# Separate early buffer for three FFN weight slabs, reassigned gate PSUM bank, TensorE warm-up, and key transposes moved inside a projection slab

A Trainium2 kernel in raw Bass, reviewed for correctness before it was run.

## The reference

~~~python
import math
import jax, jax.numpy as jnp
from jax import lax
import numpy as np
D_MODEL = 1024
BATCH = 1
SEQ = 512
DEPTH = 1
HEAD_DIM = 64
FOX_HEADS = 8
SWA_Q_HEADS = 8
SWA_KV_HEADS = 2
SWA_GROUP = SWA_Q_HEADS // SWA_KV_HEADS
WINDOW = 128
Q_BLOCK = 128
ROPE_THETA = 10000.0
D_FF = -(-8 * D_MODEL // (3 * 256)) * 256
DEEPNORM_ALPHA = (2 * DEPTH) ** 0.25
DEEPNORM_BETA = (8 * DEPTH) ** -0.25
LN_EPS = 1e-5
FOX_W = FOX_HEADS * HEAD_DIM
SWA_QW = SWA_Q_HEADS * HEAD_DIM
SWA_KVW = SWA_KV_HEADS * HEAD_DIM
IN_COLS = 3 * FOX_W + FOX_HEADS + SWA_QW + 2 * SWA_KVW + 2 * D_MODEL
kernel_name = "fox_swa_sink_gated_hybrid_deepnorm"
def layer_norm(x, g, b):
    xf = x.astype(jnp.float32)
    mu = jnp.mean(xf, axis=-1, keepdims=True)
    var = jnp.mean(jnp.square(xf - mu), axis=-1, keepdims=True)
    y = (xf - mu) * lax.rsqrt(var + LN_EPS)
    return (y * g.astype(jnp.float32) + b.astype(jnp.float32)).astype(x.dtype)
def apply_rope(x, pos):
    half = x.shape[-1] // 2
    inv_freq = ROPE_THETA ** (-jnp.arange(0, half, dtype=jnp.float32) / half)
    ang = pos[:, None] * inv_freq[None, :]
    cos = jnp.cos(ang)[None, :, None, :]
    sin = jnp.sin(ang)[None, :, None, :]
    xf = x.astype(jnp.float32)
    x1, x2 = xf[..., :half], xf[..., half:]
    out = jnp.concatenate([x1 * cos - x2 * sin, x2 * cos + x1 * sin], axis=-1)
    return out.astype(x.dtype)
def forgetting_attention(q, k, v, log_f):
    B, S, H, dh = q.shape
    nb = S // Q_BLOCK
    scale = 1.0 / math.sqrt(dh)
    c = jnp.cumsum(log_f, axis=1)
    cT = jnp.transpose(c, (0, 2, 1))
    qb = jnp.transpose(q.reshape(B, nb, Q_BLOCK, H, dh), (1, 0, 2, 3, 4))
    cb = jnp.transpose(c.reshape(B, nb, Q_BLOCK, H), (1, 0, 3, 2))
    kpos = jnp.arange(S)
    def one_block(args):
        qi, ci, i = args
        s = jnp.einsum('bqhd,bkhd->bhqk', qi, k, preferred_element_type=jnp.float32) * scale
        bias = ci[..., :, None] - cT[:, :, None, :]
        qpos = i * Q_BLOCK + jnp.arange(Q_BLOCK)
        mask = kpos[None, :] <= qpos[:, None]
        logits = jnp.where(mask[None, None], s + bias, -jnp.inf)
        p = jax.nn.softmax(logits, axis=-1)
        return jnp.einsum('bhqk,bkhd->bqhd', p.astype(v.dtype), v)
    out = lax.map(one_block, (qb, cb, jnp.arange(nb)))
    return jnp.transpose(out, (1, 0, 2, 3, 4)).reshape(B, S, H, dh)
def sliding_window_sink_attention(q, k, v, sinks):
    B, S, Hq, dh = q.shape
    W = WINDOW
    nb = S // W
    scale = 1.0 / math.sqrt(dh)
    qb = q.reshape(B, nb, W, SWA_KV_HEADS, SWA_GROUP, dh)
    def banded(t):
        tb = t.reshape(B, nb, W, SWA_KV_HEADS, dh)
        prev = jnp.concatenate([jnp.zeros_like(tb[:, :1]), tb[:, :-1]], axis=1)
        return jnp.concatenate([prev, tb], axis=2)
    kk, vv = banded(k), banded(v)
    s = jnp.einsum('bnqhgd,bnkhd->bnhgqk', qb, kk, preferred_element_type=jnp.float32) * scale
    i = jnp.arange(W)[:, None]
    j = jnp.arange(2 * W)[None, :]
    diff = W + i - j
    key_abs = jnp.arange(nb)[:, None, None] * W + j[None] - W
    mask = (diff >= 0)[None] & (diff < WINDOW)[None] & (key_abs >= 0)
    s = jnp.where(mask[None, :, None, None], s, -jnp.inf)
    sink = sinks.astype(jnp.float32).reshape(SWA_KV_HEADS, SWA_GROUP)[None, None, :, :, None, None]
    m = jnp.maximum(jnp.max(s, axis=-1, keepdims=True), sink)
    e = jnp.exp(s - m)
    denom = jnp.sum(e, axis=-1, keepdims=True) + jnp.exp(sink - m)
    p = e / denom
    out = jnp.einsum('bnhgqk,bnkhd->bnqhgd', p.astype(v.dtype), vv)
    return out.reshape(B, S, Hq, dh)
def hybrid_mixer(x, w_in, b_forget, attn_sinks, w_o_fox, w_o_swa, w_out):
    B, S, _ = x.shape
    proj = jnp.einsum('bsd,dc->bsc', x, w_in)
    sizes = [FOX_W, FOX_W, FOX_W, FOX_HEADS, SWA_QW, SWA_KVW, SWA_KVW, D_MODEL, D_MODEL]
    idx = list(np.cumsum(sizes)[:-1])
    q_f, k_f, v_f, f_logit, q_s, k_s, v_s, g_f, g_s = jnp.split(proj, idx, axis=-1)
    log_f = jax.nn.log_sigmoid((f_logit + b_forget).astype(jnp.float32))
    o_f = forgetting_attention(q_f.reshape(B, S, FOX_HEADS, HEAD_DIM),
                               k_f.reshape(B, S, FOX_HEADS, HEAD_DIM),
                               v_f.reshape(B, S, FOX_HEADS, HEAD_DIM), log_f)
    o_f = jnp.einsum('bsc,cd->bsd', o_f.reshape(B, S, FOX_W), w_o_fox)
    pos = jnp.arange(S, dtype=jnp.float32)
    qs = apply_rope(q_s.reshape(B, S, SWA_Q_HEADS, HEAD_DIM), pos)
    ks = apply_rope(k_s.reshape(B, S, SWA_KV_HEADS, HEAD_DIM), pos)
    o_s = sliding_window_sink_attention(qs, ks, v_s.reshape(B, S, SWA_KV_HEADS, HEAD_DIM), attn_sinks)
    o_s = jnp.einsum('bsc,cd->bsd', o_s.reshape(B, S, SWA_QW), w_o_swa)
    merged = jax.nn.sigmoid(g_f) * o_f + jax.nn.sigmoid(g_s) * o_s
    return jnp.einsum('bsd,de->bse', merged, w_out)
def swiglu_ffn(x, w_gate, w_up, w_down):
    h = jax.nn.silu(jnp.einsum('bsd,df->bsf', x, w_gate)) * jnp.einsum('bsd,df->bsf', x, w_up)
    return jnp.einsum('bsf,fd->bsd', h, w_down)
def setup_inputs(seed: int = 0) -> dict:
    key = jax.random.key(seed)
    ks = jax.random.split(key, 16)
    L = DEPTH
    nrm = jax.random.normal
    x = nrm(ks[0], (BATCH, SEQ, D_MODEL), jnp.float32)
    col_scale = jnp.concatenate([
        jnp.ones((2 * FOX_W,), jnp.float32),
        jnp.full((FOX_W,), DEEPNORM_BETA, jnp.float32),
        jnp.ones((FOX_HEADS + SWA_QW + SWA_KVW,), jnp.float32),
        jnp.full((SWA_KVW,), DEEPNORM_BETA, jnp.float32),
        jnp.ones((2 * D_MODEL,), jnp.float32)])
    w_in = nrm(ks[1], (L, D_MODEL, IN_COLS), jnp.float32) * (D_MODEL ** -0.5) * col_scale
    b_forget = 1.0 + 0.1 * nrm(ks[2], (L, FOX_HEADS), jnp.float32)
    attn_sinks = 0.5 * nrm(ks[3], (L, SWA_Q_HEADS), jnp.float32)
    w_o_fox = nrm(ks[4], (L, FOX_W, D_MODEL), jnp.float32) * (FOX_W ** -0.5)
    w_o_swa = nrm(ks[5], (L, SWA_QW, D_MODEL), jnp.float32) * (SWA_QW ** -0.5)
    w_out = nrm(ks[6], (L, D_MODEL, D_MODEL), jnp.float32) * (D_MODEL ** -0.5) * DEEPNORM_BETA
    ln1_g = 1.0 + 0.02 * nrm(ks[7], (L, D_MODEL), jnp.float32)
    ln1_b = 0.02 * nrm(ks[8], (L, D_MODEL), jnp.float32)
    w_gate = nrm(ks[9], (L, D_MODEL, D_FF), jnp.float32) * (D_MODEL ** -0.5)
    w_up = nrm(ks[10], (L, D_MODEL, D_FF), jnp.float32) * (D_MODEL ** -0.5)
    w_down = nrm(ks[11], (L, D_FF, D_MODEL), jnp.float32) * (D_FF ** -0.5) * DEEPNORM_BETA
    ln2_g = 1.0 + 0.02 * nrm(ks[12], (L, D_MODEL), jnp.float32)
    ln2_b = 0.02 * nrm(ks[13], (L, D_MODEL), jnp.float32)
    return {"x": x, "w_in": w_in, "b_forget": b_forget, "attn_sinks": attn_sinks,
            "w_o_fox": w_o_fox, "w_o_swa": w_o_swa, "w_out": w_out,
            "ln1_g": ln1_g, "ln1_b": ln1_b, "w_gate": w_gate, "w_up": w_up,
            "w_down": w_down, "ln2_g": ln2_g, "ln2_b": ln2_b}
def reference(x, w_in, b_forget, attn_sinks, w_o_fox, w_o_swa, w_out,
              ln1_g, ln1_b, w_gate, w_up, w_down, ln2_g, ln2_b):
    h = x
    for l in range(DEPTH):
        mix = hybrid_mixer(h, w_in[l], b_forget[l], attn_sinks[l], w_o_fox[l], w_o_swa[l], w_out[l])
        h = layer_norm(DEEPNORM_ALPHA * h + mix, ln1_g[l], ln1_b[l])
        ff = swiglu_ffn(h, w_gate[l], w_up[l], w_down[l])
        h = layer_norm(DEEPNORM_ALPHA * h + ff, ln2_g[l], ln2_b[l])
    return h
_drawn_inputs = setup_inputs
def setup_inputs(seed=0):
    import zlib
    import numpy as np
    out = dict(_drawn_inputs(seed))
    spreads = {}
    factors = {'b_forget': 64.0,
     'attn_sinks': 31.676,
     'ln1_g': 2.756,
     'ln1_b': 2.87,
     'ln2_g': 8.362,
     'ln2_b': 7.942}
    for name, (base, spread) in spreads.items():
        noise = np.random.default_rng([zlib.crc32(name.encode()), seed]).standard_normal(out[name].shape)
        drawn = base * np.exp(spread * noise) if base else spread * noise
        out[name] = __import__('jax').numpy.asarray(drawn.astype(out[name].dtype))
    for name, factor in factors.items():
        out[name] = (out[name] * factor).astype(out[name].dtype)
    return out
~~~

## The kernel before

This version passed the check below.

Parts that the change does not touch are left out, as marked.

~~~python
from contextlib import ExitStack
import numpy as np
import concourse.bass as bass
from concourse import mybir
ALU = mybir.AluOpType
ACT = mybir.ActivationFunctionType
F32 = mybir.dt.float32
F32R = mybir.dt.float32r
BF16 = mybir.dt.bfloat16
AX_X = mybir.AxisListType.X
P = 128
SEQ = 512
D = 1024
D_FF = 2816
HD = 64
HEADS = 8
FOX_W = HEADS * HD
KV_W = 2 * HD
ALPHA = 2.0 ** 0.25
LN_EPS = 1e-5
SCALE = 1.0 / HD ** 0.5
NEG = -1.0e30
TB = SEQ // P
KC = D // P
FT = D_FF // P
N_QS = (0, 1, 4, 5)
N_VK = (2, 3)
N_QF = 6
N_KF = 10
N_V = 14
N_G = 18
N_WO = 34
N_WOUT = 42
N_FF = 50
N_DN = N_FF + 2 * FT
SLABS = N_DN + FT
VK_W = 2 * KV_W + HEADS
FIRST = 4
RAW = 2
SPL = 4
AHEAD = SPL - 1
PART = (slice(0, D // 2), slice(D // 2, D))
LAST_LN = 2 * TB - 1
N_CUM = 16
WOUT_TAIL = 4
DN_TAIL = 4
ROPE_BANKS = (7, 0, 6, 5)
VK_BANKS = slice(1, 5)
K_BANK = 7
POOL_LO = (*range(10, 17), *range(N_FF, N_FF + 3))
UNITS = 16
V_BANKS = (2, 3, 4, 7)
WOUT_BANKS = ((6, 7), (0, 1), (2, 3), (4, 5))
DN_BANKS = ((2, 3), (4, 5), (6, 7), (0, 1))
FF_BANKS = ((6, 7), (0, 1))
O_BANK = 1
C_BANK = 0
def unit_step(a):
    return 6 + a if a < 8 else 19 + a - 8
def units_at(n, stage):
    return [a for a in range(UNITS) if unit_step(a) + stage == n]
def proj_bank(n):
    if n in N_QS:
        return ROPE_BANKS[N_QS.index(n)]
    if n < N_V:
        return 0 if n % 2 else 7
    return 1 if n >= 30 and n % 2 == 0 else 0
def score_regions(a):
    if a < 8:
        return [(2, 0, 128, 0, 0), (2, 128, 256, 0, 128), (3, 0, 256, 1, 384), (3, 256, 256, 2, 640)]
    return [(2, 0, 128, 0, 0), (3, 0, 256, 0, 128), (2, 128, 384, 0, 384), (4, 0, 512, 0, 768)]
def key_regions(a):
    if a < 8:
        return [(0, 256), (256, 256), (512, 256), (768, 128)]
    return [(0, 512), (512, 384), (1024, 256), (896, 128)]
def pt_parts(a):
    return [(5, 512), (6, 384)] if a < 8 else [(5, 512), (6, 512), (7, 256)]
def probT_parts_before(a):
    return sum(len(pt_parts(b)) for b in range(a))
def half(g):
    return slice(g * HD, (g + 1) * HD)
def unit_place(a):
    u = a % 8
    return u // 2, u % 2
def program(nc, xT, x, slabs, vk_slabs, rope, rope_tok, sel, b_forget, sinks, ln1_g, ln1_b, ln2_g, ln2_b, out):
    ctx = ExitStack()
    with ctx:
        base = -(-nc.sbuf_base // 64) * 64
        def at(name, kb, shape, dt=F32):
            return nc.alloc_sbuf_tensor_at(name, shape, dt, offset=base + int(kb * 1024))
        def sem(name):
            return ctx.enter_context(nc.semaphore(name))
# ... lines 93 to 109 left out
        hTh = at("hTh", 32, [P, KC, SEQ], F32R)
        hTl = at("hTl", 48, [P, KC, SEQ], F32R)
        kh_f = at("kh_f", 64, [P, HEADS, SEQ], F32R)
        kl_f = at("kl_f", 80, [P, 4, SEQ], F32R)
        q_f = at("q_f", 88, [P, HEADS, SEQ], F32R)
        v_f = at("v_f", 104, [P, TB, HEADS, 2 * HD], F32R)
        o_f = at("o_f", 88, [P, 4, 2, SEQ], F32R)
        o_s = at("o_s", 120, [P, 4, 2, SEQ], F32R)
        res = at("res", 64, [P, TB, D])
        ln1p = at("ln1p", 80, [P, 2, D])
        ffT = at("ffT", 88, [P, FT, SEQ])
        first_raw = at("first_raw", 104, [P, FIRST, KC // 2 * VK_W])
        k_rot = at("k_rot", 136, [P, TB, 2, 2, HD // 2])
        k_sin = at("k_sin", 138, [P, TB, 2, 2, HD // 2])
        cs_tok = at("cs_tok", 140, [P, TB, 2, HD // 2])
        prob = at("prob", 136, [P, 1280])
        pth = at("pth", 141, [P, 1280], F32R)
        ptl = at("ptl", 146, [P, 1280], F32R)
        mt1 = at("mt1", 136, [P, SEQ])
        mt2 = at("mt2", 138, [P, SEQ])
        mg = at("mg", 140, [P, 2, SEQ])
        raw = at("raw", 151, [P, RAW * D])
        sh = at("sh", 159, [P, SPL * D + 64], F32R)
        sl = at("sl", 175.25, [P, SPL * D + 64], F32R)
        cs = at("cs", 191.5, [P, 2, SEQ])
        bias_r = at("bias_r", 191.5, [32, SEQ], F32R)
        bias_l32 = at("bias_l32", 193.5, [32, SEQ])
        tri = at("tri", 195.5, [P, P])
        ones = at("ones", 196, [P, P])
        stack = at("stack", 196.5, [P, TB, 64])
        bias_l = at("bias_l", 195.5, [32, 2, SEQ], F32R)
        ident = at("ident", 199.5, [P, P])
        ident_b = at("ident_b", 200, [P, P], BF16)
        mask_b = at("mask_b", 200.25, [P, 2 * P], BF16)
        o_low = at("o_low", 200.75, [P, SEQ])
        o_sum = at("o_sum", 202.75, [P, SEQ])
        sel_sb = at("sel_sb", 204.75, [32, HEADS])
        bf_sb = at("bf_sb", 204.8125, [P, HEADS])
        sink_sb = at("sink_sb", 204.875, [P, HEADS])
        fg = at("fg", 205, [P, 10, TB * HEADS])
        c_hi = at("c_hi", 206.25, [P, TB * HEADS], F32R)
        nmax = at("nmax", 206.375, [P, 2, 4])
        smax = at("smax", 206.4375, [P, 2, 4])
        den = at("den", 206.5, [P, 2, 4])
        esink = at("esink", 206.5625, [P, 2, 4])
        rden = at("rden", 206.625, [P, 2, 4])
        stats = at("stats", 206.6875, [P, 2, 12])
        mv = at("mv", 206.8125, [P, 2, 2])
        rstd = at("rstd", 206.84375, [P, 2, 4])
        eps_sb = at("eps_sb", 206.90625, [P, 1])
        warm = at("warm", 206.9375, [P, 1])
        ps = ctx.enter_context(nc.psum_tensor("ps", [P, 8, 512], F32))
        x_landed = [sem(f"x_landed{c}") for c in range(KC)]
        part_landed = [sem(f"part_landed{k}") for k in range(4)]
        part_hi = sem("part_hi")
        part_lo = sem("part_lo")
        first_landed = {n: sem(f"first_landed{n}") for n in range(2, FIRST)}
        slab_landed = [sem(f"slab_landed{r}") for r in range(RAW)]
        cs_landed = sem("cs_landed")
        cs_tok_landed = sem("cs_tok_landed")
        small_landed = sem("small_landed")
        res_landed = sem("res_landed")
        ln2_landed = sem("ln2_landed")
        consts_made = sem("consts_made")
        x_hi = sem("x_hi")
        x_lo = sem("x_lo")
        hi_ready = sem("hi_ready")
        lo_ready = sem("lo_ready")
        slab_done = sem("slab_done")
        rope_rot = sem("rope_rot")
        rope_cos = sem("rope_cos")
        rope_sin = sem("rope_sin")
        rope_sum = sem("rope_sum")
        rope_hi = sem("rope_hi")
        rope_done = sem("rope_done")
        k_part = sem("k_part")
        k_rotated = sem("k_rotated")
        kT_done = sem("kT_done")
        kT_hi = sem("kT_hi")
        ks_taken = sem("ks_taken")
        vs_hi = sem("vs_hi")
        vs_taken = sem("vs_taken")
# ... lines 192 to 229 left out
        ln_rstd = sem("ln_rstd")
        ln_centred = sem("ln_centred")
        ln_scaled = sem("ln_scaled")
        ln_left = sem("ln_left")
        ln_right = sem("ln_right")
        hT_done = sem("hT_done")
        hT_hi = sem("hT_hi")
        hT_ready = sem("hT_ready")
        silu_done = sem("silu_done")
        ff_done = sem("ff_done")
        a_hi = sem("a_hi")
        a_lo = sem("a_lo")
        out_landed = sem("out_landed")
        def slot(ring, n, width=D):
            start = slot_start(n)
            return ring[:, start:start + width]
        def slot_start(n):
            return 2 * D + KC // 2 * VK_W if n == N_VK[1] else n % SPL * D
        def raw_of(n):
            if n < FIRST:
                return first_raw[:, n, 0:width_of(n)]
            return raw[:, (n % RAW) * D:(n % RAW + 1) * D]
        def landed_count(n):
            return 16 * ((n - FIRST) // RAW + 1)
        def width_of(n):
            return KC // 2 * VK_W if n in N_VK else D
        block = ctx.enter_context(nc.Block())
        @block.sync
        def _(sp):
            def load(n):
                if n < FIRST:
                    src = vk_slabs[n - N_VK[0]]
                    sp.dma_start(first_raw[:, n, 0:width_of(n)], src).then_inc(first_landed[n], 16)
                else:
                    sp.dma_start(raw[:, (n % RAW) * D:(n % RAW + 1) * D], slabs[n - 2])\
                        .then_inc(slab_landed[n % RAW], 16)
            for c in range(KC):
                sp.dma_start(x_raw[:, c, :], xT[c]).then_inc(x_landed[c], 16)
                if c < 2:
                    sp.dma_start(first_raw[:, 0, PART[c]], slabs[0][:, PART[c]]).then_inc(part_landed[c], 16)
            for q in range(2):
                sp.dma_start(first_raw[:, 1, PART[q]], slabs[1][:, PART[q]]).then_inc(part_landed[2 + q], 16)
            sp.dma_start(cs[:, :, :], rope).then_inc(cs_landed, 16)
            for n in range(2, FIRST + RAW):
                load(n)
                if n == 2:
                    sp.dma_start(cs_tok[:, :, :, :], rope_tok).then_inc(cs_tok_landed, 16)
            with sp.Fori(0, (SLABS - FIRST - RAW) // RAW) as i:
                for r in range(RAW):
                    n = FIRST + RAW + r
                    sp.wait_ge(lo_ready, i * RAW + (n - RAW + 1))
                    sp.dma_start(raw[:, (n % RAW) * D:(n % RAW + 1) * D],
                                 slabs[bass.ds(i * RAW + (n - 2), 1)].rearrange("a p n -> (a p) n"))\
                        .then_inc(slab_landed[n % RAW], 16)
            for t in range(TB):
                for half in range(2):
                    sp.wait_ge((ln_left, ln_right)[half], TB + t + 1)
                    cols = slice(512 * half, 512 * half + 512)
                    sp.dma_start(out[t * P:(t + 1) * P, cols], res[:, t, cols]).then_inc(out_landed, 16)
            sp.wait_ge(out_landed, 16 * 2 * TB)
        @block.gpsimd
        def _(pool):
            pool.memset(ident[:, :], 0.0).then_inc(consts_made, 1)
            pool.memset(ones[:, :], 1.0).then_inc(consts_made, 1)
            pool.memset(mask_b[:, :], 0.0).then_inc(consts_made, 1)
            pool.memset(stack[:, :, :], 1.0).then_inc(consts_made, 1)
            pool.wait_ge(consts_made, 4)
            pool.affine_select(out=ident[:, :], in_=ident[:, :], compare_op=ALU.not_equal, fill=1.0,
                               base=0, pattern=[[-1, P]], channel_multiplier=1).then_inc(consts_made, 1)
            pool.affine_select(out=tri[:, :], in_=ones[:, :], compare_op=ALU.is_ge, fill=0.0,
                               base=0, pattern=[[1, P]], channel_multiplier=-1).then_inc(consts_made, 1)
            pool.affine_select(out=mask_b[:, 0:P], in_=mask_b[:, 0:P], compare_op=ALU.is_gt, fill=NEG,
                               base=0, pattern=[[1, P]], channel_multiplier=-1).then_inc(consts_made, 1)
            pool.affine_select(out=mask_b[:, P:2 * P], in_=mask_b[:, P:2 * P], compare_op=ALU.is_ge, fill=NEG,
                               base=0, pattern=[[-1, P]], channel_multiplier=1).then_inc(consts_made, 1)
            pool.wait_ge(consts_made, 8)
            pool.tensor_copy(ident_b[:, :], ident[:, :]).then_inc(consts_made, 1)
            pool.memset(eps_sb[:, :], LN_EPS).then_inc(consts_made, 1)
            pool.wait_ge(x_landed[KC - 1], 16)
            pool.dma_start(sel_sb[:, :], sel).then_inc(small_landed, 16)
# ... lines 310 to 318 left out
            def slab_lo(n):
                pool.wait_ge(hi_ready, n + 1)
                pool.wait_ge(lo_ready, n)
                pool.tensor_tensor(slot(sl, n), raw_of(n), slot(sh, n).bitcast(F32), ALU.subtract)\
                    .then_inc(lo_ready, 1)
            for n in POOL_LO:
                if n < N_FF:
                    slab_lo(n)
            pool.wait_ge(pv_done, UNITS)
            pool.dma_start(res[:, :, :], x.rearrange("(t p) d -> p t d", p=P)).then_inc(res_landed, 16)
            pool.dma_start(ln1p[:, 0, :], ln1_g.partition_broadcast(P)).then_inc(res_landed, 16)
# ... lines 330 to 346 left out
            for k in range(TB):
                reciprocal_root(k)
                if k == 0:
                    pool.wait_ge(res_landed, 48)
                right_half(k)
                if k == TB - 2:
                    for n in POOL_LO:
                        if n >= N_FF:
                            slab_lo(n)
            pool.wait_ge(slab_done, N_FF)
            pool.dma_start(ln2p[:, 0, :], ln2_g.partition_broadcast(P)).then_inc(ln2_landed, 16)
            pool.dma_start(ln2p[:, 1, :], ln2_b.partition_broadcast(P)).then_inc(ln2_landed, 16)
            for k in range(TB, 2 * TB):
                reciprocal_root(k)
                if k == TB:
                    pool.wait_ge(ln2_landed, 32)
                if k != LAST_LN:
                    right_half(k)
        @block.scalar
        def _(act):
            def slab_hi(n):
                if n < FIRST:
                    act.wait_ge(first_landed[n], 16)
                else:
                    act.wait_ge(slab_landed[n % RAW], landed_count(n))
                    act.wait_ge(slab_done, n - SPL + 1)
                act.activation(slot(sh, n, width_of(n)), raw_of(n), ACT.Copy).then_inc(hi_ready, 1)
            def rope_rotate(n, k):
                b = proj_bank(n)
                act.wait_ge(slab_done, n + 1)
                act.wait_ge(rope_cos, k + 1)
                if k:
                    act.wait_ge(rope_sin, k)
                else:
                    act.wait_ge(x_lo, KC)
                for q in range(4):
                    last = act.activation(rope2[32 * (q ^ 1):32 * (q ^ 1) + 32, :], ps[32 * q:32 * q + 32, b, :],
                                          ACT.Copy, scale=SCALE)
                last.then_inc(rope_rot, 1)
            def rope_split(n, k):
                act.wait_ge(rope_sum, k + 1)
                for g in range(2):
                    last = act.activation(q_s[half(g), 2 * k + g, :], rope1[k % 2][half(g), :], ACT.Copy)
                last.then_inc(rope_hi, 1)
            def keys_hi():
# ... lines 392 to 396 left out
            def take(n):
                b = proj_bank(n)
                if n == N_VK[1]:
                    act.wait_ge(slab_done, n + 1)
                    act.wait_ge(k_part, 2)
                    act.activation(v_s[:, :, :, 0:HD],
                                   ps[:, VK_BANKS, 0:KV_W].rearrange("p t (g d) -> p t g d", g=2),
                                   ACT.Copy).then_inc(vs_hi, 1)
                elif N_QF <= n < N_KF:
                    act.wait_ge(slab_done, n + 1)
                    for g in range(2):
                        last = act.activation(q_f[half(g), 2 * (n - N_QF) + g, :], ps[half(g), b, :], ACT.Copy,
                                              scale=SCALE)
                    last.then_inc(qk_hi, 1)
                elif N_KF <= n < N_V:
                    act.wait_ge(slab_done, n + 1)
                    for g in range(2):
                        for dst in range(2):
                            last = act.activation(kh_f[half(dst), 2 * (n - N_KF) + g, :], ps[half(g), b, :], ACT.Copy)
                    last.then_inc(qk_hi, 1)
                elif n == N_G - 1:
                    act.wait_ge(slab_done, n + 1)
                    for t in range(TB):
                        act.activation(v_f[:, t, :, 0:HD], ps[:, V_BANKS[t], :].rearrange("p (h d) -> p h d", d=HD),
                                       ACT.Copy).then_inc(v_hi, 1)
                elif N_G <= n < N_WO:
                    act.wait_ge(slab_done, n + 1)
                    m, w = (n - N_G) // 2, (n - N_G) % 2
                    act.activation(gates[:, m, w, :], ps[:, b, :], ACT.Copy).then_inc(gate_taken, 1)
            def exps(a):
# ... lines 427 to 436 left out
                for i, (bank, col, w, _, off) in enumerate(score_regions(a)):
                    last = act.activation(prob[:, off:off + w], ps[:, bank, col:col + w], ACT.Exp,
                                          bias=nmax[:, b, i:i + 1], accum_out=den[:, b, i:i + 1])
                last.then_inc(exp_done, 1)
            def take_probT(a):
                act.wait_ge(probT_done, a + 1)
# ... lines 443 to 457 left out
            def rstd_root(k):
                act.wait_ge(ln_var, k + 1)
                if k == 0:
                    act.wait_ge(consts_made, 10)
                act.activation(rstd[:, k % 2, 1:2], mv[:, k % 2, 1:2], ACT.Sqrt, bias=eps_sb[:, :]).then_inc(ln_root, 1)
            def scale_right(k):
# ... lines 464 to 473 left out
            def part_of_slab_hi(n, q):
                act.wait_ge(part_landed[2 * n + q], 16)
                act.activation(slot(sh, n)[:, PART[q]], raw_of(n)[:, PART[q]], ACT.Copy)\
                    .then_inc(hi_ready if q else part_hi, 1)
            for c in range(KC):
                act.wait_ge(x_landed[c], 16)
# ... lines 480 to 486 left out
            def exp_table():
                act.activation(warm[:, :], eps_sb[:, :], ACT.Exp)
            act.wait_ge(consts_made, 10)
            exp_table()
            for n in range(1, N_WOUT + KC - WOUT_TAIL + 1):
# ... lines 492 to 538 left out
            def silu(f):
                act.wait_ge(slab_done, N_FF + 2 * f + 1)
                act.activation(sg[:, f % 2, :], ps[:, FF_BANKS[f % 2][0], :], ACT.Silu).then_inc(silu_done, 1)
            for r in range(4):
# ... lines 543 to 548 left out
            with act.Fori(1, FT // 2) as i:
                for r in range(4):
                    m = N_FF + r + AHEAD + 1
                    if r % 2:
                        fi = r // 2
                        act.wait_ge(slab_done, i * 4 + (N_FF + r))
                        act.wait_ge(ff_done, i * 2 + (fi - 1))
                        act.activation(sg[:, fi, :], ps[:, FF_BANKS[fi][0], :], ACT.Silu).then_inc(silu_done, 1)
                    act.wait_ge(slab_landed[m % RAW], i * (16 * 4 // RAW) + landed_count(m))
                    act.wait_ge(slab_done, i * 4 + (m - SPL + 1))
                    act.activation(slot(sh, m), raw_of(m), ACT.Copy).then_inc(hi_ready, 1)
            def down_step(i, r, slab, split):
                m = N_DN + r + AHEAD + 1
                if split:
                    act.wait_ge(slab_done, i * 4 + (N_DN + r - 1))
                    act.wait_ge(ff_done, i * 4 + (r + 3))
                    s = (r + 2) % SPL
                    act.activation(ah[:, s:s + 1, :], ffT[:, bass.ds(i * 4 + (r + 2), 1), :], ACT.Copy)\
                        .then_inc(a_hi, 1)
                if slab:
                    act.wait_ge(slab_landed[m % RAW], i * (16 * 4 // RAW) + landed_count(m))
                    act.wait_ge(slab_done, i * 4 + (m - SPL + 1))
                    act.activation(slot(sh, m), raw_of(m), ACT.Copy).then_inc(hi_ready, 1)
            with act.Fori(0, 4) as i:
# ... lines 573 to 581 left out
        def _(dve):
            def slab_lo(n):
                dve.wait_ge(hi_ready, n + 1)
                if n - 1 in POOL_LO:
                    dve.wait_ge(lo_ready, n)
                w = width_of(n)
                dve.tensor_tensor(slot(sl, n, w), raw_of(n), slot(sh, n, w).bitcast(F32),
                                  ALU.subtract).then_inc(lo_ready, 1)
            def low(dst, src, hi):
                return dve.tensor_tensor(dst, src, hi.bitcast(F32), ALU.subtract)
            def rope_cosine(n, k):
                dve.wait_ge(slab_done, n + 1)
                if k == 0:
                    dve.wait_ge(cs_landed, 16)
# ... lines 596 to 611 left out
            def rotate_keys():
# ... lines 613 to 620 left out
                for h in range(2):
                    dve.tensor_tensor(k_rot[:, :, :, h, :], k_rot[:, :, :, h, :], k_sin[:, :, :, h, :],
                                      ALU.add if h else ALU.subtract).then_inc(k_rotated, 1)
            def keys_low():
                dve.wait_ge(kT_hi, 1)
# ... lines 626 to 657 left out
            def forget_logits():
                dve.wait_ge(slab_done, N_VK[1] + 1)
                dve.wait_ge(small_landed, 48)
                logit = ps[:, VK_BANKS, 2 * KV_W:VK_W]
# ... lines 662 to 677 left out
            def bias_stacks():
# ... lines 679 to 682 left out
                fg_step(dve.tensor_tensor(c_lo, c_sb, c_hi[:, :].bitcast(F32), ALU.subtract))
                dve.wait_ge(consts_made, 4)
                th = lambda ap: ap.rearrange("p (t h) -> p t h", t=TB)
                fg_step(dve.tensor_scalar(stack[:, :, 0:8], th(c_hi[:, :].bitcast(F32)), -1.0, None, ALU.mult))
# ... lines 687 to 717 left out
            def normalise(a):
                b = a % 2
                dve.wait_ge(exp_done, a + 1)
                if a < 8:
                    dve.tensor_tensor(den[:, b, :], den[:, b, :], esink[:, b, :], ALU.add).then_inc(den_part, 1)
# ... lines 723 to 749 left out
            def merge(m):
                b = 2 + 2 * (m % 2)
                dve.wait_ge(slab_done, N_WO + m + 1)
                dve.wait_ge(gate_sig, m + 1)
                if m >= 1:
# ... lines 755 to 762 left out
            def merge_low(m):
                dve.wait_ge(merge_hi, m + 1)
                dve.tensor_tensor(ml[:, m, :], mg[:, m % 2, :], mh[:, m, :].bitcast(F32), ALU.subtract)\
                    .then_inc(merge_lo, 1)
            steps = [0]
            def signal(ins):
# ... lines 769 to 771 left out
            def layer_norm(k):
# ... lines 773 to 783 left out
                def residual(q):
                    if k == TB - 1:
                        dve.wait_ge(slab_done, N_FF)
                    else:
                        dve.wait_ge(block_done, 2 * (k - (k >= TB)) + q + 1)
# ... lines 789 to 817 left out
                for q in range(2 if k == LAST_LN else 1):
# ... lines 819 to 821 left out
                    dve.scalar_tensor_tensor(out=r, in0=r, scalar=rstd[:, s, 3:4], in1=params[:, 1, cols[q]],
                                             op0=ALU.mult, op1=ALU.add).then_inc(ln_right if q else ln_left, 1)
            def h_lo(t):
                tok = slice(t * P, (t + 1) * P)
# ... lines 826 to 830 left out
            def part_of_slab_lo(n, q):
                dve.wait_ge(hi_ready if q else part_hi, n + 1)
                low(slot(sl, n)[:, PART[q]], raw_of(n)[:, PART[q]], slot(sh, n)[:, PART[q]])\
                    .then_inc(lo_ready if q else part_lo, 1)
            for c in range(KC):
                dve.wait_ge(x_hi, c + 1)
# ... lines 837 to 889 left out
            def hidden(f):
                dve.wait_ge(silu_done, f + 1)
                dve.wait_ge(slab_done, N_FF + 2 * f + 2)
                dve.tensor_tensor(ffT[:, f, :], sg[:, f, :], ps[:, FF_BANKS[f][1], :], ALU.mult).then_inc(ff_done, 1)
            for r in range(4):
# ... lines 895 to 900 left out
            with dve.Fori(1, FT // 2) as i:
                for r in range(4):
                    m = N_FF + r + AHEAD + 1
                    if r % 2:
                        fi = r // 2
                        dve.wait_ge(silu_done, i * 2 + (fi + 1))
                        dve.wait_ge(slab_done, i * 4 + (N_FF + r + 1))
                        dve.tensor_tensor(ffT[:, bass.ds(i * 2 + fi, 1), :], sg[:, fi:fi + 1, :],
                                          ps[:, FF_BANKS[fi][1]:FF_BANKS[fi][1] + 1, :], ALU.mult)\
                            .then_inc(ff_done, 1)
                    dve.wait_ge(hi_ready, i * 4 + (m + 1))
                    low(slot(sl, m), raw_of(m), slot(sh, m)).then_inc(lo_ready, 1)
            def down_step(i, r, slab, split):
                m = N_DN + r + AHEAD + 1
# ... lines 915 to 919 left out
                if slab:
                    dve.wait_ge(hi_ready, i * 4 + (m + 1))
                    low(slot(sl, m), raw_of(m), slot(sh, m)).then_inc(lo_ready, 1)
            with dve.Fori(0, 4) as i:
                for r in range(4):
# ... lines 925 to 930 left out
        def _(pe):
# ... lines 932 to 938 left out
            def scores(a):
# ... lines 940 to 944 left out
                if a == 0:
                    pe.wait_ge(vs_taken, 1)
                    pe.wait_ge(ks_taken, 1)
                    pe.wait_ge(consts_made, 9)
                elif a == 8:
                    pe.wait_ge(v_taken, TB)
                    pe.wait_ge(qk_taken, 8)
                else:
                    pe.wait_ge(exp_done, a)
                if a < 8:
                    pe.wait_ge(rope_done, 1 + j)
# ... lines 956 to 973 left out
                last.then_inc(scores_done, 1)
            def turn_keys():
                pe.wait_ge(k_rotated, 2)
                pe.wait_ge(rope_rot, 1)
                pe.wait_ge(consts_made, 9)
                for t in range(TB):
                    last = pe.transpose(ps[:, K_BANK, t * P:(t + 1) * P],
# ... lines 981 to 1014 left out
                    for s in range(t):
                        pe.matmul(dst, ones[:, :], lf[:, s * HEADS:(s + 1) * HEADS], start=(s == 0), stop=False)
                    last = pe.matmul(dst, tri[:, :], lf[:, t * HEADS:(t + 1) * HEADS], start=(t == 0), stop=True)
                last.then_inc(cum_done, 1)
            def stacks():
                pe.wait_ge(fg_dve, 18)
                for t in range(TB):
                    last = pe.transpose(ps[0:64, C_BANK, t * P:(t + 1) * P], stack[:, t, :], ident[:, :])
                last.then_inc(stackT_done, 1)
            def bank_free(n):
                if n == 6:
                    pe.wait_ge(ks_taken, 1)
                elif n == 7:
                    pe.wait_ge(rope_rot, 2)
                elif 8 <= n < N_V:
                    pe.wait_ge(qk_taken, n - 7)
                elif n == N_V:
                    pe.wait_ge(exp_done, 8)
                    pe.wait_ge(qk_taken, 7)
                elif n == N_G:
                    pe.wait_ge(bias_ready, 2)
                elif N_G < n < 30:
                    pe.wait_ge(gate_taken, n - N_G)
                elif n == 30:
                    pe.wait_ge(o_sum_done, UNITS)
                elif n < N_WO and n > 30:
                    pe.wait_ge(gate_taken, n - N_G - 1)
                elif n in (N_WO, N_WO + 1):
                    pe.wait_ge(exp_done, UNITS)
                    pe.wait_ge(probT_taken, UNITS)
                elif N_WO + 2 <= n < N_WOUT:
                    pe.wait_ge(merge_taken, n - N_WO - 1)
            def slab(n, between):
                if n >= 2:
                    pe.wait_ge(lo_ready, n + 1)
                bank_free(n)
                b = proj_bank(n)
                if n in N_VK:
                    for t in range(TB):
                        dst = ps[:, VK_BANKS.start + t, 0:VK_W]
                        for i in range(KC // 2):
                            c = KC // 2 * (n - N_VK[0]) + i
                            tok = slice(t * P, (t + 1) * P)
                            last = mm3(dst, xh[:, c, tok], xl[:, c, tok], *cut(n, i * VK_W, (i + 1) * VK_W),
                                       start=(c == 0), stop=(c == KC - 1))
                elif N_V <= n < N_G:
                    for t in range(TB):
# ... lines 1062 to 1068 left out
                elif n < N_WO:
                    for c in range(KC):
                        if n < 2 and c == 0:
                            pe.wait_ge(part_lo, n + 1)
                        if n < 2 and c == KC // 2:
                            pe.wait_ge(lo_ready, n + 1)
                        if n == 0:
                            pe.wait_ge(x_lo, c + 1)
                        if c == 2:
                            between()
                        last = mm3(ps[:, b, :], *cut(n, c * P, (c + 1) * P), xh[:, c, :], xl[:, c, :],
                                   start=(c == 0), stop=(c == KC - 1))
                else:
                    pe.wait_ge(o_lo, UNITS)
                    b = 2 + 2 * (n % 2)
                    for c in range(8):
                        o = o_f[:, c, :, :] if c < 4 else o_s[:, c - 4, :, :]
                        last = mm3(ps[:, b + c // 4, :], *cut(n, c * P, (c + 1) * P), o[:, 0, :], o[:, 1, :],
                                   start=(c % 4 == 0), stop=(c % 4 == 3))
                last.then_inc(slab_done, 1)
            def rows(n, c, lhs, bank, q, t, start, stop):
                return mm3(ps[:, bank, :], *lhs(c, t), *cut(n, 512 * q, 512 * q + 512), start=start, stop=stop)
            def merged(c, t):
                return mh[:, c, t * P:(t + 1) * P], ml[:, c, t * P:(t + 1) * P]
            def turn(n):
                for a in units_at(n, 1):
                    transposes(a)
            for n in range(N_WOUT):
                for a in units_at(n, 0):
                    scores(a)
                for a in units_at(n, 2):
                    values(a)
                if n == N_QS[-1]:
                    turn_keys()
                if n == N_CUM:
                    cumulative()
                if n == N_CUM + 1:
                    stacks()
                slab(n, lambda: turn(n))
            def by_blocks(n0, first, count, lhs, banks, slab_wait, hook, signal_slabs):
                end = first + count - 1
                for t in range(TB):
                    slabwise = t == 0 or (signal_slabs and t == TB - 1)
                    order = [(c, q) for c in range(first, end + 1) for q in range(2)]
                    if not slabwise:
                        order.sort(key=lambda cq: (cq[1], cq[0]))
                    for c, q in order:
                        if t == 0 and q == 0:
                            slab_wait(c)
                        if q == 0:
                            hook(t, c)
                        last = rows(n0 + c, c, lhs, banks[t][q], q, t, start=False, stop=(c == end))
                        if signal_slabs and t == TB - 1:
                            if q == 1:
                                last.then_inc(slab_done, 1)
                        elif c == end:
                            last.then_inc(block_done, 1)
            for c in range(KC - WOUT_TAIL):
                n = N_WOUT + c
                pe.wait_ge(lo_ready, n + 1)
                pe.wait_ge(merge_lo, c + 1)
                for t in range(TB):
                    if c == 0 and t == 1:
# ... lines 1132 to 1134 left out
                    for q in range(2):
                        last = rows(n, c, merged, WOUT_BANKS[t][q], q, t, start=(c == 0), stop=False)
                last.then_inc(slab_done, 1)
            def turn_h(t):
                pe.wait_ge(ln_left, t + 1)
# ... lines 1140 to 1144 left out
            def wait_wout(c):
                pe.wait_ge(lo_ready, N_WOUT + c + 1)
                pe.wait_ge(merge_lo, c + 1)
            def between_wout(t, c):
                if t == TB - 1 and c == KC - WOUT_TAIL:
                    turn_h(0)
                if t == TB - 1 and c == KC - 1:
                    turn_h(1)
            by_blocks(N_WOUT, KC - WOUT_TAIL, WOUT_TAIL, merged, WOUT_BANKS, wait_wout, between_wout, True)
            def ff_slab(n, f, w, tokens, signal):
                for c in range(KC):
                    last = mm3(ps[:, FF_BANKS[f % 2][w], tokens], *cut(n, c * P, (c + 1) * P),
                               hTh[:, c, tokens], hTl[:, c, tokens], start=(c == 0), stop=(c == KC - 1))
                if signal:
                    last.then_inc(slab_done, 1)
            turn_h(2)
            pe.wait_ge(hT_ready, 2)
            for r in range(4):
                pe.wait_ge(lo_ready, N_FF + r + 1)
                ff_slab(N_FF + r, r // 2, r % 2, slice(0, 2 * P), False)
                if r == 2:
# ... lines 1166 to 1169 left out
            with pe.Fori(1, FT // 2) as i:
                for r in range(4):
                    n = N_FF + r
                    pe.wait_ge(lo_ready, i * 4 + (n + 1))
                    if r % 2 == 0:
                        pe.wait_ge(ff_done, i * 2 + (r // 2 - 1))
# ... lines 1176 to 1179 left out
            def down(i, r, peel):
                n = N_DN + r
                pe.wait_ge(lo_ready, i * 4 + (n + 1))
                pe.wait_ge(a_lo, i * 4 + (r + 1))
                for t in range(TB):
                    if peel and t >= 2:
                        pe.wait_ge(ff_done, FT + t - 3)
                    for q in range(2):
                        last = rows(n, r, hidden, DN_BANKS[t][q], q, t, start=peel, stop=False)
                last.then_inc(slab_done, 1)
            for r in range(4):
                down(0, r, r == 0)
# ... lines 1192 to 1196 left out
            def wait_down(c):
                pe.wait_ge(lo_ready, N_DN + c + 1)
                pe.wait_ge(a_lo, c + 1)
            by_blocks(N_DN, FT - DN_TAIL, DN_TAIL, hidden, DN_BANKS, wait_down, lambda t, c: None, False)
# ... lines 1201 to 1232 left out
def kernel(**inputs):
# ... lines 1234 to 1253 left out
    args = [nc.dram_tensor(f"in_{k}", v.shape, mybir.dt.from_np(v.dtype), kind="ExternalInput").ap()
            for k, v in arrays.items()]
    out = nc.dram_tensor("out_0", (SEQ, D), F32, kind="ExternalOutput").ap()
# ... lines 1257 to 1260 left out
~~~

## The change

The change aims to keep TensorE busier. The first three feed-forward weight slabs (50 to 52), whose low parts GpSimd makes late, get their own 12 KiB buffer in scratch that is dead after the merge, so they no longer hold the two-slot raw ring. Gate slab 28 moves to PSUM bank 3 so that it need not wait for the copy-out of slab 27, and the key transposes run in the middle of slab 5 so that their wait is covered by matmuls. Ten throwaway matmuls at the start warm the array clock while the first loads arrive.

~~~diff
--- before.py
+++ after.py
@@ -38,11 +38,13 @@
 FIRST = 4
 RAW = 2
 SPL = 4
 AHEAD = SPL - 1
+LATE = (N_FF, N_FF + 1, N_FF + 2)
 PART = (slice(0, D // 2), slice(D // 2, D))
 LAST_LN = 2 * TB - 1
 N_CUM = 16
+WARM_UP = 10
 WOUT_TAIL = 4
 DN_TAIL = 4
 ROPE_BANKS = (7, 0, 6, 5)
 VK_BANKS = slice(1, 5)
@@ -63,9 +65,9 @@
     if n in N_QS:
         return ROPE_BANKS[N_QS.index(n)]
     if n < N_V:
         return 0 if n % 2 else 7
-    return 1 if n >= 30 and n % 2 == 0 else 0
+    return {28: 3, 30: 1, 32: 1}.get(n, 0)
 def score_regions(a):
     if a < 8:
         return [(2, 0, 128, 0, 0), (2, 128, 256, 0, 128), (3, 0, 256, 1, 384), (3, 256, 256, 2, 640)]
     return [(2, 0, 128, 0, 0), (3, 0, 256, 0, 128), (2, 128, 384, 0, 384), (4, 0, 512, 0, 768)]
@@ -127,8 +129,9 @@
         ptl = at("ptl", 146, [P, 1280], F32R)
         mt1 = at("mt1", 136, [P, SEQ])
         mt2 = at("mt2", 138, [P, SEQ])
         mg = at("mg", 140, [P, 2, SEQ])
+        late_raw = at("late_raw", 136, [P, len(LATE), D])
         raw = at("raw", 151, [P, RAW * D])
         sh = at("sh", 159, [P, SPL * D + 64], F32R)
         sl = at("sl", 175.25, [P, SPL * D + 64], F32R)
         cs = at("cs", 191.5, [P, 2, SEQ])
@@ -166,8 +169,9 @@
         first_landed = {n: sem(f"first_landed{n}") for n in range(2, FIRST)}
         slab_landed = [sem(f"slab_landed{r}") for r in range(RAW)]
         cs_landed = sem("cs_landed")
         cs_tok_landed = sem("cs_tok_landed")
+        late_landed = [sem(f"late_landed{k}") for k in range(len(LATE))]
         small_landed = sem("small_landed")
         res_landed = sem("res_landed")
         ln2_landed = sem("ln2_landed")
         consts_made = sem("consts_made")
@@ -247,11 +251,14 @@
             return 2 * D + KC // 2 * VK_W if n == N_VK[1] else n % SPL * D
         def raw_of(n):
             if n < FIRST:
                 return first_raw[:, n, 0:width_of(n)]
+            if n in LATE:
+                return late_raw[:, n - LATE[0], :]
             return raw[:, (n % RAW) * D:(n % RAW + 1) * D]
         def landed_count(n):
-            return 16 * ((n - FIRST) // RAW + 1)
+            late = sum(m % RAW == n % RAW for m in LATE if m < n)
+            return 16 * ((n - FIRST) // RAW + 1 - late)
         def width_of(n):
             return KC // 2 * VK_W if n in N_VK else D
         block = ctx.enter_context(nc.Block())
         @block.sync
@@ -273,15 +280,24 @@
             for n in range(2, FIRST + RAW):
                 load(n)
                 if n == 2:
                     sp.dma_start(cs_tok[:, :, :, :], rope_tok).then_inc(cs_tok_landed, 16)
-            with sp.Fori(0, (SLABS - FIRST - RAW) // RAW) as i:
-                for r in range(RAW):
-                    n = FIRST + RAW + r
-                    sp.wait_ge(lo_ready, i * RAW + (n - RAW + 1))
-                    sp.dma_start(raw[:, (n % RAW) * D:(n % RAW + 1) * D],
-                                 slabs[bass.ds(i * RAW + (n - 2), 1)].rearrange("a p n -> (a p) n"))\
-                        .then_inc(slab_landed[n % RAW], 16)
+            def load_ring(first, end):
+                with sp.Fori(0, (end - first) // RAW) as i:
+                    for r in range(RAW):
+                        n = first + r
+                        sp.wait_ge(lo_ready, i * RAW + (n - RAW + 1))
+                        sp.dma_start(raw[:, (n % RAW) * D:(n % RAW + 1) * D],
+                                     slabs[bass.ds(i * RAW + (n - 2), 1)].rearrange("a p n -> (a p) n"))\
+                            .then_inc(slab_landed[n % RAW], 16)
+            load_ring(FIRST + RAW, LATE[0])
+            sp.wait_ge(merge_lo, KC)
+            for n in LATE:
+                sp.dma_start(late_raw[:, n - LATE[0], :], slabs[n - 2]).then_inc(late_landed[n - LATE[0]], 16)
+            n = LATE[-1] + 1
+            sp.wait_ge(lo_ready, LATE[0])
+            sp.dma_start(raw[:, (n % RAW) * D:(n % RAW + 1) * D], slabs[n - 2]).then_inc(slab_landed[n % RAW], 16)
+            load_ring(n + 1, SLABS)
             for t in range(TB):
                 for half in range(2):
                     sp.wait_ge((ln_left, ln_right)[half], TB + t + 1)
                     cols = slice(512 * half, 512 * half + 512)
@@ -366,8 +382,11 @@
         def _(act):
             def slab_hi(n):
                 if n < FIRST:
                     act.wait_ge(first_landed[n], 16)
+                elif n in LATE:
+                    act.wait_ge(late_landed[n - LATE[0]], 16)
+                    act.wait_ge(slab_done, n - SPL + 1)
                 else:
                     act.wait_ge(slab_landed[n % RAW], landed_count(n))
                     act.wait_ge(slab_done, n - SPL + 1)
                 act.activation(slot(sh, n, width_of(n)), raw_of(n), ACT.Copy).then_inc(hi_ready, 1)
@@ -1032,13 +1051,15 @@
                     pe.wait_ge(exp_done, 8)
                     pe.wait_ge(qk_taken, 7)
                 elif n == N_G:
                     pe.wait_ge(bias_ready, 2)
-                elif N_G < n < 30:
+                elif N_G < n < 28:
                     pe.wait_ge(gate_taken, n - N_G)
+                elif n == 28:
+                    pe.wait_ge(exp_done, UNITS)
                 elif n == 30:
                     pe.wait_ge(o_sum_done, UNITS)
-                elif n < N_WO and n > 30:
+                elif 28 < n < N_WO:
                     pe.wait_ge(gate_taken, n - N_G - 1)
                 elif n in (N_WO, N_WO + 1):
                     pe.wait_ge(exp_done, UNITS)
                     pe.wait_ge(probT_taken, UNITS)
@@ -1090,17 +1111,20 @@
                 return mm3(ps[:, bank, :], *lhs(c, t), *cut(n, 512 * q, 512 * q + 512), start=start, stop=stop)
             def merged(c, t):
                 return mh[:, c, t * P:(t + 1) * P], ml[:, c, t * P:(t + 1) * P]
             def turn(n):
+                if n == N_QS[-1]:
+                    turn_keys()
                 for a in units_at(n, 1):
                     transposes(a)
+            pe.wait_ge(consts_made, 4)
+            for _ in range(WARM_UP):
+                pe.matmul(ps[:, VK_BANKS.start, 0:P], ones[:, :], ones[:, :], start=True, stop=True)
             for n in range(N_WOUT):
                 for a in units_at(n, 0):
                     scores(a)
                 for a in units_at(n, 2):
                     values(a)
-                if n == N_QS[-1]:
-                    turn_keys()
                 if n == N_CUM:
                     cumulative()
                 if n == N_CUM + 1:
                     stacks()
~~~

## The check

The check is the build for the chip, then a run in the instruction-level simulator with its race detector on. The run must end, and the outputs must be finite and agree with the reference within bounds. The ways it can end:

A. it passes
B. a data race: two accesses to the same memory (SBUF, PSUM or DRAM) that nothing orders, a PSUM bank conflict among them
C. a semaphore race: a wait that different increments can meet, or an increment or clear that is not ordered with a wait and can change what the wait sees
D. deadlock or hang: instructions wait on each other for ever, whether the build finds the cycle, the simulator stops, or the run times out
E. NaN or inf turns up in an output or on the way
F. wrong values: finite, but they differ from the reference by more than the check allows
G. a read of memory that was never written or still holds another tile's data, or an access out of bounds
H. the build refuses the kernel: no space, an operand or instruction that the hardware rules do not allow, or a check of the builder such as low-precision accumulation
I. the chip stops the program with an error

## The review, before the run

**late_raw (136–148 KB).** Among others, it aliases `prob`, `pth`, `ptl`, `mt1`, `mt2` and `mg`. The only writers are three DMAs behind `sp.wait_ge(merge_lo, KC)`.
- The eighth `merge_lo` follows `merge_hi` 8, so the copy out of `mg` is over.
- It also follows `slab_done` 42. On PE that comes after the last `values`, so the probability tiles are dead too.
- Readers are ordered: `slab_hi` waits `late_landed`, and GpSimd's `slab_lo` waits `hi_ready`.
- No visible tensor reuses the range later; `ffT` ends at 132 KB. The allocations in lines 93–109 are not shown. The visible layout suggests most of them lie below 64 KB.

**Raw ring.**
- `load_ring(6, 50)` runs 22 trips and loads 6..49.
- Slab 53 goes to slot 1 after `lo_ready` ≥ 50, which covers slab 49, that slot's last user.
- `load_ring(54, 116)` runs 31 trips and loads 54..115. The top DRAM index is 113 of 114 slabs.
- Slab 54 waits `lo_ready` ≥ 53, and slot 0's last user is slab 48.
- No two DMAs on one `slab_landed` semaphore are in flight together.

**landed_count.**
- Slab 53: 25 − 1 = 24. Slot 1 carried 5..49 (23 slabs) plus 53, so 24.
- Slab 54: 26 − 2 = 24, being 23 plus 1.
- Slab 55: 25, correct.
- Slab 58, through the loop form: 24 + 2 = 26, being 23 + 3.
- Slab 98: 48 − 2 = 46, being 23 + 23. Slab 99: 48 − 1 = 47, being 23 + 24.

**Deadlock through SP.** While SP waits for `merge_lo` 8, all slabs up to 49 are already issued, and no merge needs slab 50 or later. ACT's `slab_hi(50)` already waited for `slab_done` 47. That falls inside the last-block pass of the WOUT tail and itself needs `merge_lo` 8. No new cycle appears.

**Bank 3 for slab 28.**
- The last scores unit is 15, at step 26, and its exponentials read bank 3. `pe.wait_ge(exp_done, UNITS)` covers them. The row maxima come earlier, because they feed the exponentials' bias.
- The transposes of unit 15, at step 27, already need its probabilities, so the wait cannot block for ever.
- PE and `take` both use `proj_bank`, so they agree on the bank.
- Slab 29 waits `gate_taken` 10, which is slab 27, the previous user of bank 0.
- Slabs 31, 32 and 33 wait 12, 13 and 14, covering slabs 29, 30 and 31.
- Slab 34 writes banks 2 and 3. PE has passed `gate_taken` 14 by then, and slab 28 is number 11.

**turn_keys inside slab 5.**
- Slab 5 accumulates in bank 5 and the transposes write bank 7. By the Trainium skill's PSUM page, a starting write clears bits only in its own bank, so the open group survives.
- The moved wait now sits behind `lo_ready` 6. With `AHEAD` = 3, slab 5 is split around step 2, well before anything waits for the turned keys.
- Bank 7's old contents are released by `rope_rot` 1, which itself follows `rope_cos` 1.
- `prob` overwrites `k_rot` only after `scores(0)`, which is later on PE.

**Warm-up.**
- `consts_made` ≥ 4 means exactly the four memsets, since GpSimd waits on 4 before further increments. `ones` is therefore written.
- The matmuls write finite values to bank 1, columns 0–127. Slab 2 later restarts that bank with `start=(c == 0)`, and no engine reads it in between.
- Ten complete groups overwrite one region on one engine. The skill's TensorE page says matmuls complete in program order.
- fp32 operands match those of `cumulative`. `bias_l` overwrites `ones` only after the cumulative sums and stacks.

**Numerics and build.** The arithmetic of the result is unchanged. Three semaphores are added, and the aliasing address is well inside SBUF.

**Least trust.** The `late_raw` lifetime, because some allocations and call sites are hidden; after that, how the race detector treats repeated PE overwrites.

A 88%, B 4%, C 1%, D 3%, E 0.5%, F 1.5%, G 1%, H 0.9%, I 0.1%

Forecast: A.

## The result

The version passed the check.

## Which parts matter

Each of these was run through the same check:

- the change without its part at lines 251 to 283 (from `return raw[:, (n % RAW) * D:(n % RAW + 1) * D]`) of the kernel before: deadlocked ("DeadlockException: Deadlock detected! / simulate(): machine quiescent with 30 timeline(s) still parked — deadlock: /   core 0 I-1976: parked on SemWait { wait: SyncWait { sync_type: semaphore, id: 189, ant_name: Some("hT_hi"), wait_mode: sem_ge_imm, wait_value: Some(3), wait_reg: None }, receive_overhead_ns: 7 }")
- the change without its part at lines 370 to 1040 (from `else:`) of the kernel before: deadlocked ("DeadlockException: Deadlock detected! / simulate(): machine quiescent with 30 timeline(s) still parked — deadlock: /   core 0 I-2013: parked on SemWait { wait: SyncWait { sync_type: semaphore, id: 189, ant_name: Some("hT_hi"), wait_mode: sem_ge_imm, wait_value: Some(3), wait_reg: None }, receive_overhead_ns: 7 }")
- the change without its part at lines 1094 to 1102 (from `for a in units_at(n, 1):`) of the kernel before: passed the check

## Why

The riskiest place is the hand-over between the two-slot raw ring and `late_raw`, because SP and ACT must agree on which semaphore covers slabs 50 to 52, and GpSimd waits behind ACT through `hi_ready`. Two runs with one part left out deadlock here, and the printed counts show why.

**Consumer moved, producer not.** Without the part at lines 251 to 283, `slab_hi` still waits `act.wait_ge(late_landed[n - LATE[0]], 16)`. The only increments of `late_landed` are SP's three DMAs into `late_raw`, which are gone. ACT cannot pass slab 50. `lo_ready` stops at 50, and the old SP loop stops at slab 52, which needs `lo_ready` 51.

**Producer moved, consumer not.** Without the part at lines 370 to 1040, `slab_hi(50)` falls into the `else:` branch and waits `slab_landed[0]` ≥ 16·24 = 384.
- Slot 0 carried 4, 6, …, 48, which is 23 slabs or 368.
- The next slot-0 load is slab 54, the first DMA of `load_ring(n + 1, SLABS)`. It waits `lo_ready` ≥ 53.
- `lo_ready` 51 needs GpSimd's `slab_lo(50)`, which waits `hi_ready` 51, which ACT's `slab_hi(50)` would make.

ACT, GpSimd and SP therefore close a cycle. Both reports print a wait on `hT_hi` for 3, one of 30 parked timelines. It names a victim and not the root.

**Counts in the full version.** `landed_count` subtracts the late slabs that bypass the ring.
- Slab 53: 25 − 1 = 24, against 23 slabs (5 to 49) plus 53.
- Slab 54: 26 − 2 = 24, against 23 plus 54.
- Slab 58, on trip i = 1 with r = 0: 24 + 2 = 26, against 23 plus 54, 56 and 58.

Without `- late`, slab 53 would wait for 25 landings in slot 1. The 25th is slab 55, which needs `lo_ready` 54 and so slab 53 itself (that slip alone: not run).

**Reuse of 136–148 KB.** `sp.wait_ge(merge_lo, KC)` puts the loads behind the last `merge_low`, which reads `mg` after `merge_hi`. The last use of the probability tiles comes before slab 34, the first slab that a merge waits for.

**Bank 3 for slab 28.** The new wait in `bank_free` needs the new bank in `proj_bank`. With bank 0 kept and the new wait on `exp_done` alone, slab 28 could write while slab 27's copy is pending (not run). The wait on `exp_done` itself may be redundant. Unit 15's transposes sit in slab 27, earlier in PE order, and need its probabilities. The second left-out run drops this wait too, but there slab 28 waits for `gate_taken` 10 instead, so it does not settle the question.

**turn_keys and warm-up.** Leaving out lines 1094 to 1102 also passes, so neither the moved call of `turn_keys` nor the warm-up is needed for correct results. With them, the transposes write bank 7 while slab 5 accumulates in bank 5. The warm-up writes only bank 1, which slab 2 restarts with `start=(c == 0)`.

The runs do not settle which instruction parked first, and none tests the `merge_lo` guard alone. No timing is given, so any gain in speed is open.

## On a chip

The pass leaves open whether the ten warm-up matmuls help, since the Trainium skill's TensorE page says the clock is released by about 3.4 µs of sustained activity in a free-running window, so the effect varies from run to run. The new loads keep at most one DMA in flight per landing semaphore, by the code, which avoids the early passing that the skill's DMA page describes. No chip run is shown.

## The review in hindsight

The forecast was right. The deciding step was recounting the ring: "Slab 53: 25 − 1 = 24. Slot 1 carried 5..49 (23 slabs) plus 53, so 24", carried on to slabs 54, 58, 98 and 99, together with the trip counts and limits of both `load_ring` calls. The two deadlocked runs show that the hand-over of slabs 50 to 52 is a place where this change can hang, and the review checked that place under "Deadlock through SP".

It named the `late_raw` lifetime as the least trusted place. The runs neither confirm nor refute that ranking, because none weakens the `merge_lo` guard alone.

One gap is small. For bank 3 it noted that unit 15's transposes at step 27 already need its probabilities, but used this only to show that the wait on `exp_done` cannot block for ever. The same fact suggests that the wait adds no ordering. This does not alter the result.

## What to carry to other kernels

When some trips of a ring are moved to a buffer of their own, change the loader, the consumer's wait and the cumulative landing count together. Recount the landings for the first trips after the gap and for the loops that continue with an offset. Leaving out either the loader's part or the consumer's part deadlocked here, and the printed parked wait was on a different semaphore, so trace back from it to the first count that cannot be reached.
